# A change to a kernel

A Trainium2 kernel in raw Bass. Each change is traced through the code before it is run; then its result is given, and at the end why.

## The inputs

From the reference program:

~~~python
D_MODEL = 1024
BATCH = 1
SEQ = 1024
DEPTH = 2
CHUNK = 64
QBLOCK = 128
PLE_DIM = 256
EPS = 1e-6
NEG_INF = -1e30
MLA_HEADS = 8
MLA_NOPE = 64
MLA_ROPE = 32
MLA_V = 64
MLA_Q_LORA = 384
MLA_KV_LORA = 256
ROPE_THETA = 10000.0
CHK_HEADS = 8
CHK_DIM = 64
LEFT_CHUNKS = 8
REL_CLIP = 256
FOX_HEADS = 16
FOX_DIM = 64
MLA_WIDTH = MLA_HEADS * MLA_V
CHK_WIDTH = CHK_HEADS * CHK_DIM
FOX_WIDTH = FOX_HEADS * FOX_DIM
AB_SIZES = (MLA_Q_LORA, MLA_KV_LORA, MLA_ROPE, MLA_WIDTH, CHK_WIDTH, CHK_WIDTH, CHK_WIDTH, CHK_WIDTH)
AB_IN = sum(AB_SIZES)
FOX_SIZES = (FOX_WIDTH, FOX_WIDTH, FOX_WIDTH, FOX_WIDTH, FOX_HEADS)
FOX_IN = sum(FOX_SIZES)
N_AB = (DEPTH + 1) // 2
N_FOX = DEPTH // 2
kernel_name = 'hybrid_mla_chunkrel_fox_trunk'
_drawn_inputs = setup_inputs
def setup_inputs(seed: int = 0) -> dict:
    key = jax.random.key(seed)
    ks = jax.random.split(key, 24)
    def nrm(k, shape, scale):
        return jax.random.normal(k, shape, jnp.float32) * scale
    def gain(k, shape):
        return 1.0 + nrm(k, shape, 0.05)
    offsets = jax.random.randint(ks[2], (BATCH, 1), 0, 4096, dtype=jnp.int32)
    positions = offsets + jnp.arange(SEQ, dtype=jnp.int32)[None, :]
    return {
        'x': nrm(ks[0], (BATCH, SEQ, D_MODEL), 1.0),
        'p': nrm(ks[1], (DEPTH, BATCH, SEQ, PLE_DIM), 1.0),
        'positions': positions,
        'norm_g': gain(ks[3], (DEPTH, D_MODEL)),
        'ab_w_in': nrm(ks[4], (N_AB, D_MODEL, AB_IN), D_MODEL ** -0.5),
        'mla_q_norm': gain(ks[5], (N_AB, MLA_Q_LORA)),
        'mla_w_uq': nrm(ks[6], (N_AB, MLA_Q_LORA, MLA_HEADS * (MLA_NOPE + MLA_ROPE)), MLA_Q_LORA ** -0.5),
        'mla_kv_norm': gain(ks[7], (N_AB, MLA_KV_LORA)),
        'mla_w_ukv': nrm(ks[8], (N_AB, MLA_KV_LORA, MLA_HEADS * (MLA_NOPE + MLA_V)), MLA_KV_LORA ** -0.5),
        'mla_q_gain': gain(ks[9], (N_AB, MLA_NOPE + MLA_ROPE)),
        'mla_k_gain': gain(ks[10], (N_AB, MLA_NOPE + MLA_ROPE)),
        'chk_q_gain': gain(ks[11], (N_AB, CHK_DIM)),
        'chk_k_gain': gain(ks[12], (N_AB, CHK_DIM)),
        'chk_rel_bias': nrm(ks[13], (N_AB, CHK_HEADS, 2 * REL_CLIP + 1), 0.1),
        'ab_w_out': nrm(ks[14], (N_AB, MLA_WIDTH + CHK_WIDTH, D_MODEL), (MLA_WIDTH + CHK_WIDTH) ** -0.5),
        'fox_w_in': nrm(ks[15], (N_FOX, D_MODEL, FOX_IN), D_MODEL ** -0.5),
        'fox_b_f': 2.0 + nrm(ks[16], (N_FOX, FOX_HEADS), 0.1),
        'fox_q_gain': gain(ks[17], (N_FOX, FOX_DIM)),
        'fox_k_gain': gain(ks[18], (N_FOX, FOX_DIM)),
        'fox_w_out': nrm(ks[19], (N_FOX, FOX_WIDTH, D_MODEL), FOX_WIDTH ** -0.5),
        'pe_w': nrm(ks[20], (DEPTH, PLE_DIM, D_MODEL), PLE_DIM ** -0.5),
        'pe_gate_norm': gain(ks[21], (DEPTH, D_MODEL)),
        'pe_gate_w': nrm(ks[22], (DEPTH, D_MODEL, D_MODEL), D_MODEL ** -0.5),
    }
def setup_inputs(seed=0):
    import zlib
    import numpy as np
    out = dict(_drawn_inputs(seed))
    spreads = {}
    factors = {'norm_g': 3.229,
     'mla_q_norm': 8.0,
     'mla_kv_norm': 8.0,
     'mla_q_gain': 8.0,
     'mla_k_gain': 8.0,
     'chk_q_gain': 8.0,
     'chk_k_gain': 8.0,
     'chk_rel_bias': 8.0,
     'fox_b_f': 16.186,
     'fox_q_gain': 7.658,
     'fox_k_gain': 7.649,
     'pe_gate_norm': 23.195}
    for name, (base, spread) in spreads.items():
        noise = np.random.default_rng([zlib.crc32(name.encode()), seed]).standard_normal(out[name].shape)
        drawn = base * np.exp(spread * noise) if base else spread * noise
        out[name] = __import__('jax').numpy.asarray(drawn.astype(out[name].dtype))
    for name, factor in factors.items():
        out[name] = (out[name] * factor).astype(out[name].dtype)
    return out
~~~

## The kernel

This version passes the check below. Parts that the changes do not touch are left out, as marked.

~~~python
from contextlib import ExitStack
import numpy as np
import concourse.bass as bass
from concourse import mybir
F32 = mybir.dt.float32
F32R = mybir.dt.float32r
BF16 = mybir.dt.bfloat16
I32 = mybir.dt.int32
ALU = mybir.AluOpType
ACT = mybir.ActivationFunctionType
AX_X = mybir.AxisListType.X
AX_XY = mybir.AxisListType.XY
P = 128
D = 1024
S = 1024
KD = D // P
ST = S // P
HALF = 512
# ... lines 19 to 23 left out
HEADS = 8
NOPE, ROPE, VDIM = 64, 32, 64
QK = NOPE + ROPE
MROWS = QK + 8
QLORA, KVLORA = 384, 256
# ... lines 29 to 33 left out
CLIP = 256
FH = 16
# ... lines 36 to 42 left out
def wait(eng, sem, value):
    if isinstance(value, int) and value <= 0:
        return
    eng.wait_ge(sem, value)
def build(nc, x, p, positions, norm_g, ab_w_in, mla_q_norm, mla_w_uq, mla_kv_norm, mla_w_ukv,
# ... lines 48 to 51 left out
    def dram(name, shape):
        return nc.dram_tensor(name, shape, F32, kind="Internal").ap()
# ... lines 54 to 56 left out
    s_v = dram("s_v", [FH, P, ST, P])
    s_g = dram("s_g", [FH, 64, S])
    s_mq = dram("s_mq", [2, HEADS, QK, S])
    s_mk = dram("s_mk", [2, HEADS, QK, S])
    f_q = dram("f_q", [2, FH, 64, S])
    f_k = dram("f_k", [2, FH, 64, S])
    f_v = dram("f_v", [FH, P, ST, P])
    f_g = dram("f_g", [FH, 64, S])
    s_cum = dram("s_cum", [FH, 3, S])
    s_rel = dram("s_rel", [HEADS, 768])
# ... lines 67 to 72 stand in the diff
            self.stack, self.tag, self.numbers = stack, tag, []
        def sb(self, name, shape, dt=F32):
            return self.stack.enter_context(nc.sbuf_tensor(f"{self.tag}_{name}", shape, dt))
        def ps(self, name, shape, dt=F32):
            return self.stack.enter_context(nc.psum_tensor(f"{self.tag}_{name}", shape, dt))
        def sem(self, name):
            handle = self.stack.enter_context(nc.semaphore(f"{self.tag}_{name}"))
            self.numbers.append(handle.num)
            return handle
# ... lines 82 to 87 left out
    G = Space(top, "g")
    a_hi = G.sb("a_hi", [P, KD, S], F32R)
    a_lo = G.sb("a_lo", [P, KD, S], F32R)
    ident = G.sb("ident", [P, P])
    ident_b = G.sb("ident_b", [P, P], BF16)
    causal = G.sb("causal", [P, P], BF16)
    gcol = G.sb("gcol", [P, 6])
    b_f = G.sb("b_f", [FH, 1])
    one = G.sb("one", [P, ST])
    CHK_Q, CHK_K, FOX_Q, FOX_K, MLA_Q, MLA_K = range(6)
# ... lines 98 to 103 stand in the diff
        q, k, qx, kx = (qk_area[:, b, n, :] for n in range(4))
        if kind == "mla":
            pairs = [(q[0:QK], qs[0]), (k[0:QK], ks[0]), (qx[0:QK], qs[1]), (kx[0:QK], ks[1])]
# ... lines 107 to 111 left out
        if kind == "fox":
# ... lines 113 to 117 left out
    tail_stored = G.sem("tail_stored")
    TAIL = 2
    def first_parts(n):
        part = slice(n * HALF, (n + 1) * HALF)
        return w_raw[:, part], area[:, part], area[:, W_CAP:2 * W_CAP][:, part]
    class Weights:
        def __init__(self, sp, cap, table, early=0, ready=0):
# ... lines 125 to 189 left out
    bias_wrote = G.sem("bias_wrote")
    skewed, rows_stored = G.sem("skewed"), G.sem("rows_stored")
    def stage_ab():
        with ExitStack() as st:
# ... lines 194 to 241 left out
            rows_made = sp.sem("rows_made")
            x_sq, x_inv, x_root, x_made = sp.sem("x_sq"), sp.sem("x_inv"), sp.sem("x_root"), sp.sem("x_made")
            summed = sp.sem("summed")
            squared, inverted, rooted, scaled = (sp.sem(n) for n in ("squared", "inverted", "rooted", "scaled"))
# ... lines 246 to 271 left out
            NU = len(units)
# ... lines 273 to 353 left out
            with nc.Block() as block:
# ... lines 355 to 462 left out
                    def evacuate(u):
                        kind, c, t = units[u]
                        src = acc[:, banks[u][0]:banks[u][-1] + 1, :]
                        act.wait_ge(summed, u + 1)
                        if ("e", u) in outs_at:
                            o = outs_at["e", u]
                            slot_free(o)
                            if kind == "v":
                                nc.scalar.activation(small_of_v(staged[:, o % 4, 0:HALF], False).bitcast(F32R),
                                                     src[:, 0, 0:256].rearrange("q (c b n) -> q c b n", c=2, b=2),
                                                     ACT.Copy).then_inc(out_made, 1)
                                return
                            if kind == "g":
                                nc.scalar.activation(staged[:, o % 4, 0:HALF], src[:, 0, :], ACT.Silu).then_inc(out_made, 1)
                                return
                            heads = src.rearrange("q b (h n) -> q b h n", n=P)
                            nc.scalar.activation(small_of_v(staged[:, o % 4, :], False).bitcast(F32R), v_of(u), ACT.Copy)\
                                .then_inc(out_made, 1)
                            nc.scalar.activation(sq[:, 0:HALF].rearrange("q (b h n) -> q b h n", b=2, h=4),
                                                 heads[:, :, :, 0:NOPE], ACT.Square).then_inc(squared, 1)
                        e = norm_at[u]
                        if kind == "lq":
                            nc.scalar.activation(sq[:, 0:QLORA], src[:, 0, 0:QLORA], ACT.Square,
                                                 accum_out=ss[:, e % 4, 0:1]).then_inc(squared, 1)
                        elif kind == "lk":
                            nc.scalar.activation(kr[:, t, :], src[:, 0, KVLORA:KVLORA + ROPE], ACT.Copy)
                            nc.scalar.activation(sq[:, HALF:HALF + ROPE], src[:, 0, KVLORA:KVLORA + ROPE], ACT.Square,
                                                 accum_out=kr_ss[:, 0, t:t + 1])
                            nc.scalar.activation(sq[:, 0:KVLORA], src[:, 0, 0:KVLORA], ACT.Square,
                                                 accum_out=ss[:, e % 4, 0:1]).then_inc(squared, 1)
                        elif kind == "qk":
                            nc.scalar.activation(sq[:, 0:HALF], src[:, 0, :], ACT.Square).then_inc(squared, 1)
                        elif kind == "mq":
                            nc.scalar.activation(sq[:, 0:768].rearrange("q (b n) -> q b n", b=2), src[:, :, 0:384],
                                                 ACT.Square).then_inc(squared, 1)
                        w = 1 if kind in ("lq", "lk") else 8
                        act.wait_ge(inverted, e + 1)
                        nc.scalar.activation(root[:, e % 4, 0:w], inv[:, e % 4, 0:w], ACT.Sqrt).then_inc(rooted, 1)
# ... lines 501 to 564 left out
                def _(pe):
# ... lines 566 to 607 left out
                    def unit(u, part):
# ... lines 609 to 637 left out
                        else:
                            w_hi, w_lo = wt.halves(c)
                            block, cols = slice(n // 2 * P, (n // 2 + 1) * P), slice(n % 2 * HALF, (n % 2 + 1) * HALF)
                            for k in range(KD):
                                for w, a in ((w_hi, a_hi), (w_hi, a_lo), (w_lo, a_hi)):
                                    last = nc.tensor.matmul(dst, w[:, k, block], a[:, k, cols],
# ... lines 644 to 657 left out
                def _(dve):
# ... lines 659 to 696 left out
                    def evacuate(u):
# ... lines 698 to 700 left out
                        if kind in ("v", "mk"):
# ... lines 702 to 710 left out
                            nc.vector.tensor_tensor(small_of_v(slot, True).bitcast(F32R), src, small_of_v(slot, False),
                                                    ALU.subtract).then_inc(lo_made, 1)
# ... lines 713 to 731 left out
                        nc.vector.reciprocal(inv[:, r, 0:w], ms[:, r, 0:w]).then_inc(inverted, 1)
# ... lines 733 to 764 left out
                        else:
                            by_two = root[:, r, :].rearrange("q (b h) -> q b h", b=2).unsqueeze(3)
                            heads = row.rearrange("q (h n) -> q h n", h=8)
# ... lines 768 to 774 left out
                    def bias_row():
                        dve.wait_ge(rel_in, 16)
                        far = 639 - CLIP
# ... lines 778 to 814 left out
                    def sines():
                        dve.wait_ge(sined, 1)
                        for j in range(2):
# ... lines 818 to 820 left out
                            for a, sign in ((0, -1.0), (1, 1.0)):
                                last = nc.vector.scalar_tensor_tensor(
# ... lines 823 to 842 left out
                    nc.vector.tensor_scalar(rows_of[:, 1, :].rearrange("r (t n) -> r t n", t=ST).bitcast(F32R), diagonal, NEG,
                                            None, ALU.mult).then_inc(rows_made, 1)
                    nc.vector.tensor_copy(ident_b[:], ident[:])
                    for what, n in steps:
# ... lines 847 to 863 left out
                        elif what == "tables" and n == 2:
                            bias_row()
                            sines()
# ... lines 867 to 873 stand in the diff
        NPAIR = heads // 2
        TILES = NT * heads
        fox = kinds[0] == "fox"
        is_chk = [kinds[s // NT] == "chk" for s in range(TILES)]
        first_chk = kinds.index("chk") if "chk" in kinds else heads
        def lowest(s):
            return max(0, s % NT - BAND // P + 1) if is_chk[s] else 0
        def turned(s):
            js = list(range(lowest(s), s % NT + 1))
# ... lines 883 to 890 left out
        for hd in range(1, heads):
# ... lines 892 to 902 left out
        with ExitStack() as st:
            sp = Space(st, tag)
            q, k, qx, kx = (qk_area[:, :, n, :] for n in range(4))
            far = sp.sb("far", [P, 2, NU, 2, 2 * P])
            prob = sp.sb("prob", [P, 3, S])
            extra = None if fox else sp.sb("extra", [P, 2, BAND])
            v = sp.sb("v", [P, 2, ST, P], F32R)
            gate = sp.sb("gate", [P, 2, S])
            gi = sp.sb("gi", [P, S])
            o = sp.sb("o", [P, 2, S])
# ... lines 913 to 920 stand in the diff
            in_qk = [sp.sem("in_qk0"), sp.sem("in_qk1")]
            in_v = [sp.sem("in_v0"), sp.sem("in_v1")]
            in_g = [sp.sem("in_g0"), sp.sem("in_g1")]
            in_x = [sp.sem("in_x0"), sp.sem("in_x1")]
            scored, maxed, exped = sp.sem("scored"), sp.sem("maxed"), sp.sem("exped")
# ... lines 926 to 931 stand in the diff
            last_gi, last_gated, last_hi = sp.sem("last_gi"), sp.sem("last_gated"), sp.sem("last_hi")
            with nc.Block() as block:
                @block.sync
                def _(sync):
                    def load_v(hd):
                        b = hd % 2
                        wait(sync, pv_done, NU * (hd - 1))
                        sync.dma_start(v[:, b].bitcast(F32), v_of(hd)).then_inc(in_v[b], 16)
                    def load_extra(hd):
                        b = hd % 2
                        if hd >= first_chk + 2:
                            sync.wait_ge(maxed, NT * (hd - 1))
                        sync.dma_start(extra[:, b, :], extra_of(hd)).then_inc(in_x[b], 16)
                    def load_gate(m):
                        wait(sync, gi_done, m - 1)
                        sync.dma_start(gate[:, m % 2, :], g_of(m)).then_inc(in_g[m % 2], 16)
                    sync.wait_ge(tail_stored, 16 * TAIL * nth)
                    for hd in range(heads):
                        if hd > 0:
                            wait(sync, scored, NT * (hd - 1))
# ... lines 952 to 957 left out
                    sync.dma_start(w_raw[:, 0:KD * 256].rearrange("q (k n) -> q k n", k=KD),
                                   w_next[:, 0:256].rearrange("(k q) n -> q k n", q=P)).then_inc(pre_w, 16)
                @block.tensor
                def _(pe):
                    def score(s):
                        hd, t = divmod(s, NT)
                        b, lo = hd % 2, lowest(s)
                        mla = kinds[hd] == "mla"
                        if s == 0:
                            pe.wait_ge(pre_qk, pre_value)
                        elif t == 0:
                            pe.wait_ge(in_qk[b], qk_at[hd])
                        if s >= 2:
                            pe.wait_ge(maxed if is_chk[s - 2] else exped, s - 1)
# ... lines 972 to 978 left out
                        for m, (a, kk, r) in enumerate(terms):
# ... lines 980 to 983 left out
                            if fox and m == 0:
                                nc.tensor.matmul(dst[:, dst.shape[1] - 1, w - P:w], ident_b[:], causal[:], start=False, stop=False)
                        ins.then_inc(scored, 1)
                    def turn_p(s):
                        lo = lowest(s)
                        pe.wait_ge(exped, s + 1)
                        for n, js in enumerate(turned(s)):
                            g = piece(s) + n
                            wait(pe, pt_lo_done, g - 1)
                            for m, j in enumerate(js):
# ... lines 994 to 1005 stand in the diff
                        b = hd % 2
                        pe.wait_ge(pt_lo_done, piece(2 * uu + 2))
                        if u == 0:
                            pe.wait_ge(in_v[b], 16 * (hd // 2 + 1))
                        lo0, lo1 = lowest(2 * uu), lowest(2 * uu + 1)
                        js = list(range(lo1, 2 * u + 1)) + [2 * u + 1] + list(range(lo0, lo1))
                        terms = [(j, part) for j in js for part in (pt_hi, pt_lo)]
                        cut = len(js) // 2 * 2
                        for m, (j, part) in enumerate(terms):
                            if (m >= cut) != part_of:
                                continue
                            cols = slice(P, 2 * P) if j == 2 * u + 1 else slice(0, P) if j < lo1 else slice(0, 2 * P)
                            ins = nc.tensor.matmul(pv[:, uu % 2, 0, cols], v[:, b, j, :], part[:, u % 2, j - lo0, cols],
                                                   start=(m == 0), stop=(m == len(terms) - 1))
                        if part_of:
                            ins.then_inc(pv_done, 1)
                    for s in range(TILES + 5):
                        if s < TILES:
                            score(s)
                        if 0 <= s - 2 < TILES:
                            turn_p(s - 2)
# ... lines 1027 to 1046 stand in the diff
                            g = piece(s) + n
                            act.wait_ge(pieces_turned, g + 1)
                            wait(act, pv_done, u - 1)
                            at = js[0] - lowest(2 * u)
# ... lines 1051 to 1062 stand in the diff
                        nc.scalar.activation(a_hi[:, m, :], o[:, m % 2, :], ACT.Copy).then_inc(out_hi, 1)
                    def give_last(u):
                        cols = slice(2 * u * P, 2 * (u + 1) * P)
# ... lines 1066 to 1079 stand in the diff
                        part = s - TILES - 1
                        if 0 <= part < W_READY:
                            raw, hi, _ = first_parts(part)
                            act.wait_ge(pre_w, 16 * nth)
                            nc.scalar.activation(hi, raw, ACT.Copy).then_inc(part_hi, 1)
                @block.vector
                def _(dve):
                    def row_max(s):
                        hd, t = divmod(s, NT)
# ... lines 1089 to 1092 left out
                        if chk:
                            wait(dve, pieces_turned, piece(s - 2) if s >= 3 else 0)
                            wait(dve, exped, s - 3)
                            if t == 0:
                                dve.wait_ge(in_x[b], 16 * ((hd - first_chk) // 2 + 1))
                            nc.vector.tensor_tensor_reduce(out=in_pieces(prob[:, s % 3, :], s),
                                                           in0=in_banks(scores[:, t % 2, :], s),
                                                           in1=in_pieces(extra[:, b, BAND - n:BAND], s), scale=-1.0, scalar=BIG,
                                                           op0=ALU.add, op1=ALU.min, accum_out=r).then_inc(maxed, 1)
                            return
                        if s >= 4:
# ... lines 1104 to 1112 stand in the diff
                            g = piece(s) + n
                            dve.wait_ge(pt_hi_done, g + 1)
                            at = js[0] - lowest(2 * u)
                            where = (slice(None), u % 2, slice(at, at + len(js)), slice((s % 2) * P, (s % 2 + 1) * P))
                            nc.vector.tensor_tensor(pt_lo[where], turn[:, g % 2, 0:len(js), :], pt_hi[where].bitcast(F32),
                                                    ALU.subtract).then_inc(pt_lo_done, 1)
# ... lines 1119 to 1124 stand in the diff
                            .then_inc(o_done, 1)
                    def gate_last(u):
# ... lines 1127 to 1132 stand in the diff
                        dve.wait_ge(last_gi, u + 1)
                        dve.wait_ge(o_done, NU * (heads - 1) + u + 1)
                        nc.vector.tensor_tensor(o[:, m % 2, cols], o[:, m % 2, cols], gi[:, cols], ALU.mult)\
                            .then_inc(last_gated, 1)
                    def give_last(u):
# ... lines 1138 to 1143 stand in the diff
                        if s >= 3 and s % 2 == 1 and s - 2 < TILES:
                            invert((s - 3) // 2)
                        if 0 <= s - 2 < TILES:
                            evacuate(s - 2)
                        if s >= 6 and s % 2 == 0:
                            take_o((s - 6) // 2)
                        part = s - TILES - 1
                        if 0 <= part < W_READY:
                            raw, hi, lo = first_parts(part)
                            dve.wait_ge(part_hi, part + 1)
                            nc.vector.tensor_tensor(lo, raw, hi.bitcast(F32), ALU.subtract)
                        uu = (s - 6) // 2
                        if uu >= NU * (heads - 1):
                            if s % 2 == 0:
                                gate_last(uu % NU)
                            else:
# ... lines 1160 to 1176 stand in the diff
        with ExitStack() as st:
            sp = Space(st, tag)
            w_fox = fox_w_in[0]
            KP = PLE // P
# ... lines 1181 to 1220 left out
            squared, inverted, rooted, scaled = (sp.sem(n) for n in ("squared", "inverted", "rooted", "scaled"))
# ... lines 1222 to 1234 left out
            NU = len(units)
# ... lines 1236 to 1321 left out
            with nc.Block() as block:
# ... lines 1323 to 1390 left out
                def _(act):
                    def slot_free(o):
                        wait(act, stored[o % 4], 16 * sum(stores[o % 4:o:4]))
                    def norm(m):
                        which, n = m // 4, m % 4
                        act.wait_ge(e_added if which else added, 12 + n + 1)
                        for tt in range(2):
                            t = 2 * n + tt
                            nc.scalar.activation(sq[:].bitcast(BF16)[:, tt * D:(tt + 1) * D], h[:, t, :], ACT.Square,
                                                 accum_out=n_ss[:, 0, which * ST + t:which * ST + t + 1]).then_inc(n_sq, 1)
# ... lines 1401 to 1407 left out
                    def evacuate(u):
                        kind, c, t = units[u]
                        if kind == "o":
                            return
                        act.wait_ge(summed, u + 1)
                        src = acc[:, u % 4, :]
                        if kind == "e":
                            g = u - NO
                            wait(act, e_added, g - 1)
                            nc.scalar.activation(gt[:, g % 2, :], src, ACT.Sigmoid).then_inc(gate_done, 1)
                        elif kind == "qk":
                            e = norm_at[u]
                            nc.scalar.activation(sq[:, 0:HALF], src, ACT.Square).then_inc(squared, 1)
                            act.wait_ge(inverted, e + 1)
                            nc.scalar.activation(root[:, e % 4, :], inv[:, e % 4, :], ACT.Sqrt).then_inc(rooted, 1)
                        else:
                            o = outs_at["e", u]
                            slot_free(o)
                            if c == V0:
                                nc.scalar.activation(f_tok[:, t, :], src[:, 256:256 + FH], ACT.Copy).then_inc(f_copied, 1)
                            if kind == "v":
                                nc.scalar.activation(small_of_v(staged[:, o % 4, :], False).bitcast(F32R),
                                                     src[:, 0:256].rearrange("q (c b n) -> q c b n", c=2, b=2),
                                                     ACT.Copy).then_inc(out_made, 1)
                            else:
                                nc.scalar.activation(staged[:, o % 4, :], src, ACT.Silu).then_inc(out_made, 1)
# ... lines 1434 to 1484 left out
                def _(pe):
# ... lines 1486 to 1489 left out
                    def norm_turn(n):
                        pe.wait_ge(n_made, n + 1)
                        for i in range(2):
                            j = jobs_at["nt", n] + i
                            tp_ready(j)
                            for k in range(4):
                                last = nc.tensor.transpose(tp[:, j % 2, k * P:(k + 1) * P],
                                                           ub[:, n % 4, (4 * i + k) * P:(4 * i + k + 1) * P], ident[:])
                            last.then_inc(turned, 1)
                    def p_turn(n):
# ... lines 1500 to 1503 left out
                        for k in range(KP):
                            for tt in range(2):
                                last = nc.tensor.transpose(tp[:, j % 2, (2 * k + tt) * P:(2 * k + tt + 1) * P],
                                                           pr[:, 2 * n + tt, k * P:(k + 1) * P], ident[:])
                        last.then_inc(turned, 1)
                    def turn(u):
# ... lines 1510 to 1513 left out
                        for hp in range(2):
                            for tt in range(2):
                                last = nc.tensor.transpose(tp[:, j % 2, (2 * hp + tt) * P:(2 * hp + tt + 1) * P],
                                                           rows[:, tt, hp * P:(hp + 1) * P], ident[:])
                        last.then_inc(turned, 1)
                    def f_turn():
                        pe.wait_ge(f_copied, ST)
                        for i in range(2):
                            j = jobs_at["f", 0] + i
                            tp_ready(j)
                            for t in range(4):
                                last = nc.tensor.transpose(tp[0:FH, j % 2, t * P:(t + 1) * P], f_tok[:, 4 * i + t, :], ident[:])
                            last.then_inc(turned, 1)
                    def tokens(dst, c, t, m_hi, m_lo, k0, kt, n, by_parts=False):
                        w_hi, w_lo = wt.halves(c)
                        for k in range(kt):
                            if by_parts and k % 2 == 0:
                                wait(pe, wt.lo_done, k // 2 + 1 - W_READY)
                            for a, w in ((m_hi, w_hi), (m_hi, w_lo), (m_lo, w_hi)):
                                last = nc.tensor.matmul(dst, a[:, k, t * P:(t + 1) * P], w[:, k0 + k, 0:n],
# ... lines 1534 to 1536 left out
                    def unit(u, part):
# ... lines 1538 to 1545 left out
                        if kind in ("o", "e", "qk"):
# ... lines 1547 to 1550 left out
                            last = tokens(dst[:, cols], c, 2 * n + part, a_hi, a_lo, 0, KD, 256, u == 0 and part == 0)
                            if kind == "e":
                                if part == 0:
                                    wait(pe, gated, u - NO - 1)
                                last = tokens(pacc[:, u % 2, cols], c, 2 * n + part, p_hi, p_lo, KD, KP, 256)
                            if part == 0:
                                return
                        elif kind == "v":
                            last = tokens(dst[:, 0:table[c][1]], c, n, a_hi, a_lo, 0, KD, table[c][1])
                        else:
                            w_hi, w_lo = wt.halves(c)
                            block, cols = slice(n // 2 * P, (n // 2 + 1) * P), slice(n % 2 * HALF, (n % 2 + 1) * HALF)
                            for k in range(KD):
                                for w, a in ((w_hi, a_hi), (w_hi, a_lo), (w_lo, a_hi)):
                                    last = nc.tensor.matmul(dst, w[:, k, block], a[:, k, cols],
                                                            start=(k == 0 and w is w_hi and a is a_hi),
                                                            stop=(k == KD - 1 and w is w_lo))
                        last.then_inc(summed, 1)
# ... lines 1569 to 1582 left out
                def _(dve):
# ... lines 1584 to 1588 left out
                    def norm(m):
# ... lines 1590 to 1593 left out
                        nc.vector.reciprocal(n_ss[:, 2, at], n_ss[:, 1, at]).then_inc(n_inv, 1)
# ... lines 1595 to 1603 left out
                    def split(s, lo, src, hi):
                        dve.wait_ge(tp_hi, s + 1)
                        nc.vector.tensor_tensor(lo, src, hi.bitcast(F32), ALU.subtract).then_inc(tp_lo, 1)
                    def turn(u):
# ... lines 1608 to 1611 left out
                        nc.vector.scalar_tensor_tensor(out=staged_lo[:, o % 4, :], in0=tp[:, j % 2, :],
                                                       scalar=gcol[:, at:at + 1], in1=staged[:, o % 4, :], op0=ALU.mult,
                                                       op1=ALU.subtract).then_inc(lo_made, 1)
                    def evacuate(u):
                        kind, c, t = units[u]
                        rows = slice(2 * t, 2 * t + 2)
                        if kind == "v":
                            o = outs_at["e", u]
                            dve.wait_ge(out_made, o + 1)
                            nc.vector.tensor_tensor(small_of_v(staged[:, o % 4, :], True).bitcast(F32R),
                                                    acc[:, u % 4, 0:256].rearrange("q (c b n) -> q c b n", c=2, b=2),
                                                    small_of_v(staged[:, o % 4, :], False), ALU.subtract)\
                                .then_inc(lo_made, 1)
                        if kind == "o":
                            dve.wait_ge(summed, u + 1)
                            if c == O0:
                                dve.wait_ge(h_in[t], 16)
                            at = h[:, rows, 256 * c:256 * (c + 1)]
                            nc.vector.tensor_tensor(at, two(acc, u % 4), at, ALU.add).then_inc(added, 1)
                        elif kind == "e":
                            g = u - NO
                            dve.wait_ge(gate_done, g + 1)
                            nc.vector.tensor_tensor(gt[:, g % 2, :], pacc[:, u % 2, :], gt[:, g % 2, :], ALU.mult)\
                                .then_inc(gated, 1)
                            dve.wait_ge(gated, g + 1)
                            at = h[:, rows, 256 * (c - E0):256 * (c - E0 + 1)]
                            nc.vector.tensor_tensor(at, at, two(gt, g % 2), ALU.add).then_inc(e_added, 1)
                        elif kind == "qk":
                            e = norm_at[u]
                            r = e % 4
                            dve.wait_ge(squared, e + 1)
                            link(nc.vector.tensor_reduce(ss[:, r, :], sq[:, 0:HALF].rearrange("q (h n) -> q h n", h=8),
                                                         AX_X, ALU.add))
                            link(nc.vector.tensor_scalar(ms[:, r, :], ss[:, r, :], 1.0 / FD, EPS, ALU.mult, ALU.add))
                            nc.vector.reciprocal(inv[:, r, :], ms[:, r, :]).then_inc(inverted, 1)
                            dve.wait_ge(rooted, e + 1)
                            if e >= 2:
                                dve.wait_ge(turned, jobs_at["t", order_of_norm[e - 2]] + 1)
                            nc.vector.tensor_tensor(y[:, e % 2, :].rearrange("q (h n) -> q h n", h=8),
                                                    acc[:, u % 4, :].rearrange("q (h n) -> q h n", h=8),
                                                    root[:, r, :].unsqueeze(2).to_broadcast([P, 8, FD]), ALU.mult)\
                                .then_inc(scaled, 1)
                    def sum_gates(part):
# ... lines 1655 to 1659 left out
                        elif part == 3:
                            dve.wait_ge(f_act, 3)
                            dve.wait_ge(f_dve, 1)
                            nc.vector.tensor_tensor(e, e, z, ALU.subtract).then_inc(f_dve, 1)
# ... lines 1664 to 1670 left out
                        elif part == 6:
                            dve.wait_ge(f_dve, 4)
                            nc.vector.tensor_tensor(neg_cum, neg_cum, c_hi, ALU.subtract).then_inc(f_dve, 1)
# ... lines 1674 to 1676 left out
                        elif part == 8:
                            dve.wait_ge(f_dve, 6)
                            nc.vector.tensor_tensor(neg_cum, neg_cum, c_mid, ALU.subtract).then_inc(f_dve, 1)
# ... lines 1680 to 1704 left out
    def part(src, at=0):
        return lambda n: src[n + at]
    def split_head(src):
        return lambda n: src[:, n]
    with top, nc.allow_non_contiguous_dma(reason="gains, a column each"):
        pairs_g = s_g.rearrange("(c h) q n -> c (h q) n", h=2)
        pairs_fg = f_g.rearrange("(c h) q n -> c (h q) n", h=2)
        stage_ab()
# ... lines 1713 to 1722 stand in the diff
        "fox_w_in", "fox_b_f", "fox_q_gain", "fox_k_gain", "fox_w_out", "pe_w", "pe_gate_norm", "pe_gate_w"]
def kernel(**inputs):
    import concourse.bacc as bacc
# ... lines 1726 to 1737 left out
~~~

## The check

Each version is built for the chip and then run in the instruction-level simulator with its race detector on. The run must end, and the outputs must be finite and agree with the reference within bounds. A version can fail by a data race, a semaphore race, a deadlock, NaN or inf, wrong values, a read of memory that it has not written, or a refusal by the build. The simulator fills memory that was never written with NaN and refuses most reads of bytes that still belong to an earlier tile.

## Change 1, to the kernel above

~~~diff
--- before.py
+++ after.py
@@ -67,6 +67,7 @@
     s_rep = dram("s_rep", [HEADS, P, 768])
     m_chunk = dram("m_chunk", [2, ST, S])
     m_ones = dram("m_ones", [3, S])
+    s_inv = dram("s_inv", [FH, S])
     s_bias = dram("s_bias", [HEADS, P, BAND])
     class Space:
         def __init__(self, stack, tag):
@@ -98,6 +99,7 @@
     area = G.sb("area", [P, 12 * S], F32R)
     w_raw = G.sb("w_raw", [P, 3 * S])
     pre_qk, pre_w = G.sem("pre_qk"), G.sem("pre_w")
+    inv_out, inv_in = G.sem("inv_out"), G.sem("inv_in")
     qk_area = area[:, 0:8 * S].rearrange("r (b i n) -> r b i n", b=2, i=4)
     QK_LOADS = {"mla": 7, "chk": 6, "fox": 8}
     def load_qk(sync, kind, b, qs, ks, extra, come):
@@ -867,7 +869,7 @@
                         elif what == "tables":
                             roped()
             sp.end()
-    def stage_attention(tag, kinds, q_of, k_of, v_of, g_of, extra_of, pre_value, w_next, nth):
+    def stage_attention(tag, kinds, q_of, k_of, v_of, g_of, extra_of, pre_value, w_next, nth, inv_from):
         NT = ST
         NU = NT // 2
         heads = len(kinds)
@@ -913,8 +915,9 @@
             pt_hi = area[:, 8 * S:12 * S].rearrange("q (u j n) -> q u j n", u=2, j=S // P)
             pt_lo = sp.sb("pt_lo", [P, 2, S // P, 2 * P], F32R)
             neg_max = sp.sb("neg_max", [P, 4])
-            total = sp.sb("total", [P, 4, 2])
-            inverse = sp.sb("inverse", [P, 4, 2])
+            total = sp.sb("total", [P, 2, NT])
+            inverse = sp.sb("inverse", [P, 2, P])
+            inv_rows = sp.sb("inv_rows", [NT, 2, P])
             scores = sp.ps("scores", [P, 2, S])
             turn = sp.ps("turn", [P, 2, 4, P])
             pv = sp.ps("pv", [P, 2, 2, 2 * P])
@@ -926,6 +929,7 @@
             pieces_turned = sp.sem("pieces_turned")
             pt_hi_done, pt_lo_done = sp.sem("pt_hi_done"), sp.sem("pt_lo_done")
             inverted, spread, pv_done = sp.sem("inverted"), sp.sem("spread"), sp.sem("pv_done")
+            inv_turned, rows_made = sp.sem("inv_turned"), sp.sem("rows_made")
             far_done, gi_done, o_done = sp.sem("far_done"), sp.sem("gi_done"), sp.sem("o_done")
             gated, out_hi, out_lo = sp.sem("gated"), sp.sem("out_hi"), sp.sem("out_lo")
             part_hi = sp.sem("part_hi")
@@ -994,12 +998,15 @@
                                 last = nc.tensor.transpose(turn[:, g % 2, m, :], prob[:, s % 3, (j - lo) * P:(j - lo + 1) * P],
                                                            ident[:])
                             last.then_inc(pieces_turned, 1)
-                    def spread_sums(uu):
-                        wait(pe, o_done, uu - 1)
-                        pe.wait_ge(inverted, uu + 1)
+                    def turn_inverse(hd):
+                        pe.wait_ge(inverted, hd + 1)
+                        nc.tensor.transpose(pv[:, (NU - 1) % 2, 1, 0:P], inverse[:, hd % 2, :], ident[:]).then_inc(inv_turned, 1)
+                    def spread_sums(u):
+                        pe.wait_ge(inverted, heads + u)
                         for i in range(2):
-                            last = nc.tensor.transpose(pv[:, uu % 2, 1, i * P:(i + 1) * P],
-                                                       inverse[:, uu % 4, i:i + 1].to_broadcast([P, P]), ident[:])
+                            last = nc.tensor.transpose(pv[:, u % 2, 1, i * P:(i + 1) * P],
+                                                       inverse[:, (heads - 1) % 2, 2 * u + i:2 * u + i + 1].to_broadcast([P, P]),
+                                                       ident[:])
                         last.then_inc(spread, 1)
                     def times_v(uu, part_of):
                         hd, u = divmod(uu, NU)
@@ -1027,20 +1034,27 @@
                         if s >= 5 and s % 2 == 1:
                             times_v((s - 5) // 2, True)
                         if 4 <= s < TILES + 4 and s % 2 == 0:
-                            spread_sums((s - 4) // 2)
-                            times_v((s - 4) // 2, False)
+                            uu = (s - 4) // 2
+                            wait(pe, o_done, uu - 1)
+                            if uu >= NU * (heads - 1):
+                                spread_sums(uu % NU)
+                            elif uu % NU == NU - 1:
+                                turn_inverse(uu // NU)
+                            times_v(uu, False)
                 @block.scalar
                 def _(act):
                     def exp(s):
                         t, chk = s % NT, is_chk[s]
                         act.wait_ge(maxed, s + 1)
+                        if t == 0:
+                            wait(act, inverted, s // NT - 1)
                         if not chk:
                             wait(act, pieces_turned, piece(s - 2) if s >= 3 else 0)
                         p = in_pieces(prob[:, s % 3, :], s)
                         src = p if chk else in_banks(scores[:, t % 2, :], s)
                         nc.scalar.activation(p, src, ACT.Exp, bias=neg_max[:, s % 4:s % 4 + 1],
                                              scale=-1.0 if chk else 1.0,
-                                             accum_out=total[:, s // 2 % 4, s % 2:s % 2 + 1]).then_inc(exped, 1)
+                                             accum_out=total[:, s // NT % 2, t:t + 1]).then_inc(exped, 1)
                     def evacuate(s):
                         u = s // 2
                         for n, js in enumerate(turned(s)):
@@ -1051,12 +1065,15 @@
                             nc.scalar.activation(pt_hi[:, u % 2, at:at + len(js), (s % 2) * P:(s % 2 + 1) * P],
                                                  turn[:, g % 2, 0:len(js), :], ACT.Copy).then_inc(pt_hi_done, 1)
                     def take_far(uu):
-                        b, m = uu // NU % 2, uu // (2 * NU)
+                        b, m, u = uu // NU % 2, uu // (2 * NU), uu % NU
+                        last = uu >= NU * (heads - 1)
                         act.wait_ge(pv_done, uu + 1)
-                        act.wait_ge(spread, uu + 1)
+                        if last:
+                            act.wait_ge(spread, u + 1)
                         if uu % (2 * NU) == 0:
                             wait(act, out_lo, m - 1)
-                        nc.scalar.activation(far[64 * b:64 * b + 64, m % 2, uu % NU], pv[64 - 64 * b:P - 64 * b, uu % 2],
+                        what = slice(0, 2 if last else 1)
+                        nc.scalar.activation(far[64 * b:64 * b + 64, m % 2, u, what], pv[64 - 64 * b:P - 64 * b, uu % 2, what],
                                              ACT.Copy).then_inc(far_done, 1)
                     def give(m):
                         act.wait_ge(gated, m + 1)
@@ -1066,14 +1083,14 @@
                         act.wait_ge(last_gated, u + 1)
                         nc.scalar.activation(a_hi[:, NPAIR - 1, cols], o[:, (NPAIR - 1) % 2, cols], ACT.Copy).then_inc(last_hi, 1)
                     for s in range(TILES + 6):
+                        if 0 <= s - 2 < TILES:
+                            evacuate(s - 2)
                         if s >= 6 and s % 2 == 0:
                             take_far((s - 6) // 2)
-                        if 0 <= s - 2 < TILES:
-                            evacuate(s - 2)
                         if s < TILES:
                             exp(s)
                         m = s // (2 * NT) - 1
-                        if s % (2 * NT) == 9 and 0 <= m < NPAIR - 1:
+                        if s % (2 * NT) == 12 and 0 <= m < NPAIR - 1:
                             give(m)
                         if s % 2 == 1 and (s - 7) // 2 >= NU * (heads - 1):
                             give_last((s - 7) // 2 % NU)
@@ -1104,9 +1121,16 @@
                             dve.wait_ge(exped, s - 3)
                         nc.vector.tensor_reduce(r, in_banks(scores[:, t % 2, :], s), AX_XY, ALU.max, negate=True).then_inc(maxed, 1)
                     def invert(uu):
+                        hd, u = divmod(uu, NU)
+                        b = hd % 2
+                        tiles = slice(0, NT)
+                        if hd == heads - 1:
+                            tiles = slice(2 * u, 2 * u + 2)
+                        elif u < NU - 1:
+                            return
                         dve.wait_ge(exped, 2 * uu + 2)
-                        wait(dve, spread, uu - 3)
-                        nc.vector.reciprocal(inverse[:, uu % 4, :], total[:, uu % 4, :]).then_inc(inverted, 1)
+                        wait(dve, inv_turned, hd - 1)
+                        nc.vector.reciprocal(inverse[:, b, tiles], total[:, b, tiles]).then_inc(inverted, 1)
                     def evacuate(s):
                         u = s // 2
                         for n, js in enumerate(turned(s)):
@@ -1119,6 +1143,12 @@
                     def take_o(uu):
                         hd, u = divmod(uu, NU)
                         b, m = hd % 2, hd // 2
+                        if u == NU - 1 and hd < heads - 1:
+                            dve.wait_ge(pv_done, uu + 1)
+                            dve.wait_ge(inv_turned, hd + 1)
+                            wait(dve, inv_out, 16 * (inv_from + hd - 1))
+                            dve.wait_ge(far_done, uu + 1)
+                            nc.vector.tensor_copy(inv_rows[:, b, :], pv[0:NT, uu % 2, 1, 0:P]).then_inc(rows_made, 1)
                         r, cols = slice(64 * b, 64 * b + 64), slice(2 * u * P, 2 * (u + 1) * P)
                         dve.wait_ge(far_done, uu + 1)
                         nc.vector.tensor_tensor(o[r, m % 2, cols], pv[r, uu % 2, 0, :], far[r, m % 2, u, 0, :], ALU.add)\
@@ -1127,6 +1157,7 @@
                         m, cols = NPAIR - 1, slice(2 * u * P, 2 * (u + 1) * P)
                         if u == 0:
                             dve.wait_ge(in_g[m % 2], 16 * (m // 2 + 1))
+                            dve.wait_ge(inv_in, 16 * (inv_from + heads - 1))
                             wait(dve, gated, m)
                         nc.vector.tensor_tensor(gi[:, cols], gate[:, m % 2, cols], far[:, m % 2, u, 1, :], ALU.mult)\
                             .then_inc(last_gi, 1)
@@ -1138,6 +1169,7 @@
                         m, cols = NPAIR - 1, slice(2 * u * P, 2 * (u + 1) * P)
                         dve.wait_ge(last_hi, u + 1)
                         nc.vector.tensor_tensor(a_lo[:, m, cols], o[:, m % 2, cols], a_hi[:, m, cols].bitcast(F32), ALU.subtract)
+                    nc.vector.memset(inverse[:], 0.0)
                     for s in range(TILES + 6):
                         if s < TILES:
                             row_max(s)
@@ -1160,17 +1192,33 @@
                                 give_last(uu % NU)
                 @block.gpsimd
                 def _(pool):
+                    def spread_inverse(hd):
+                        b, m = hd % 2, hd // 2
+                        pool.wait_ge(rows_made, hd + 1)
+                        pool.dma_start(s_inv[hd].rearrange("(t q) -> t q", q=P), inv_rows[:, b, :]).then_inc(inv_out, 16)
+                        pool.wait_ge(inv_out, 16 * (inv_from + hd + 1))
+                        wait(pool, gi_done, m - 1)
+                        pool.dma_start(far[64 * b:64 * b + 64, m % 2, :, 1, :],
+                                       s_inv[hd:hd + 1].rearrange("o (u n) -> o u n", u=NU).to_broadcast([64, NU, 2 * P]))\
+                            .then_inc(inv_in, 16)
+                    def small_parts(m):
+                        pool.wait_ge(out_hi, m + 1)
+                        nc.gpsimd.tensor_tensor(a_lo[:, m, :], o[:, m % 2, :], a_hi[:, m, :].bitcast(F32), ALU.subtract).then_inc(out_lo, 1)
                     for m in range(NPAIR - 1):
+                        spread_inverse(2 * m)
+                        if m > 0:
+                            small_parts(m - 1)
+                        spread_inverse(2 * m + 1)
                         pool.wait_ge(in_g[m % 2], 16 * (m // 2 + 1))
-                        pool.wait_ge(far_done, 2 * NU * (m + 1))
+                        pool.wait_ge(inv_in, 16 * (inv_from + 2 * m + 2))
                         wait(pool, gated, m)
                         nc.gpsimd.tensor_tensor(in_units(gi[:]), in_units(gate[:, m % 2, :]), far[:, m % 2, :, 1, :], ALU.mult)\
                             .then_inc(gi_done, 1)
                         pool.wait_ge(gi_done, m + 1)
                         pool.wait_ge(o_done, 2 * NU * (m + 1))
                         nc.gpsimd.tensor_tensor(o[:, m % 2, :], o[:, m % 2, :], gi[:], ALU.mult).then_inc(gated, 1)
-                        pool.wait_ge(out_hi, m + 1)
-                        nc.gpsimd.tensor_tensor(a_lo[:, m, :], o[:, m % 2, :], a_hi[:, m, :].bitcast(F32), ALU.subtract).then_inc(out_lo, 1)
+                    spread_inverse(heads - 2)
+                    small_parts(NPAIR - 2)
             sp.end()
     def stage_oe(tag, layer, w_out, residual):
         more = layer == 0
@@ -1713,10 +1761,10 @@
         mq, mk, cq, ck = (split_head(src) for src in (s_mq, s_mk, s_q, s_k))
         stage_attention("ab", ["mla"] * HEADS + ["chk"] * HEADS,
                         lambda n: mq(n) if n < HEADS else cq(n - HEADS), lambda n: mk(n) if n < HEADS else ck(n - HEADS),
-                        part(s_v), part(pairs_g), part(s_bias, -HEADS), 16 * QK_LOADS["mla"], ab_w_out[0], 1)
+                        part(s_v), part(pairs_g), part(s_bias, -HEADS), 16 * QK_LOADS["mla"], ab_w_out[0], 1, 0)
         stage_oe("m", 0, ab_w_out[0], x[0].rearrange("(t q) n -> t q n", q=P))
         stage_attention("fox", ["fox"] * FH, split_head(f_q), split_head(f_k), part(f_v), part(pairs_fg), part(s_cum),
-                        16 * (QK_LOADS["mla"] + QK_LOADS["fox"]), fox_w_out[0], 2)
+                        16 * (QK_LOADS["mla"] + QK_LOADS["fox"]), fox_w_out[0], 2, FH - 1)
         stage_oe("t", 1, fox_w_out[0], s_h)
 _INS = ["x", "p", "positions", "norm_g", "ab_w_in", "mla_q_norm", "mla_w_uq", "mla_kv_norm", "mla_w_ukv",
         "mla_q_gain", "mla_k_gain", "chk_q_gain", "chk_k_gain", "chk_rel_bias", "ab_w_out",
~~~

### Trace

**1. Hunks in order.**
- DRAM row buffer `s_inv` [16, 1024].
- Top-level semaphores `inv_out`, `inv_in`.
- New parameter `inv_from`: 0, then `FH - 1` = 15.
- `total` becomes [P,2,8], `inverse` [P,2,128]; new `inv_rows` [8,2,128]; semaphores `inv_turned`, `rows_made`.
- PE: `turn_inverse` for each head but the last, `spread_sums` for the last head only, and the `o_done` wait moves out to the loop.
- ACT: `exp` waits on `inverted` and has a new accumulator address; `take_far` copies one or two rows; `evacuate` moves ahead of `take_far`; `give` moves from 9 to 12.
- DVE: `invert` per head, a copy in `take_o`, an `inv_in` wait in `gate_last`, a memset of `inverse`.
- Pool: DMA out and broadcast back, `small_parts` delayed, `far_done` wait removed.

**2. Space.** NT=8, NU=4, heads=16, TILES=128. Top level: a_hi+a_lo 65536, small tiles 1084, area 49152, w_raw 12288, giving 128060 B. Attention: far 16384, prob 12288, extra 5120 (BAND is left out; 640 fits `far = 639 - CLIP`), v 8192, gate 8192, gi 4096, o 8192, pt_lo 16384, neg_max 16, total 64, inverse 1024, inv_rows 1024, giving 80976 B. The sum is 209036 against about 212992 usable (the Trainium skill's SBUF page: 224 KiB less 16 KiB of scratch). It fits with 3.9 KB spare, and padding of a few tiles does not use that up.

**3. Names.** `sp.sem("rows_made")` also exists in `stage_ab`. Could the tags collide? Both stages already create `inverted` through their own Space, so equal tags would have clashed before. No clash.

**4. `total` reuse.** Head hd writes `total[:, hd%2, t]`. At t=0 ACT waits for `inverted` ≥ hd-1, which is the reciprocal of head hd-2. Head 2 waits 1 and head 15 waits 14. That reciprocal runs in DVE iteration 8(hd-2)+9 = 8hd-7, before tile 8hd. The reciprocal reads eight written columns after `exped` ≥ 8(hd+1).

**5. `inverted` counts.** Heads 0..14 give 15 increments; the last head gives four. `turn_inverse(hd)` waits hd+1; `spread_sums(u)` waits 16+u, which is 15 plus u+1. Exact.

**6. `inverse` contents.** The transpose reads all 128 columns, of which only 8 come from the reciprocal. Is the rest NaN? `nc.vector.memset(inverse[:], 0.0)` runs first on DVE. The first reciprocal waits for `exped`, which follows `maxed`, raised by DVE instructions issued behind the memset in its strict FIFO; PE then waits for `inverted`. Zeros are in place. Overwrite: `wait(dve, inv_turned, hd - 1)` covers head hd-2; for head 15 it is 14, covering head 13. In the last head, later reciprocals write columns 2u, 2u+1, while spread u-1 reads others.

**7. PSUM bank.** `pv[:, x]` is 2x256 fp32, exactly one bank. `turn_inverse` writes `pv[:, 1, 1, 0:P]` for u=3, after `wait(pe, o_done, uu - 1)`, so the bank's former reader is done. `times_v(uu, False)` follows; its start clears written-bits, not data, so the transposed rows survive. The preceding group ended at odd s, so no open sum is cut. Does DVE's copy meet ACT in the bank? The copy follows `dve.wait_ge(far_done, uu + 1)` and `pv_done`; the next PE write needs the `o_done` raised after it. No collision.

**8. Layout.** Row t, column q of the transpose is inverse[q,t]; it goes to s_inv[hd, 128t+q]. Reading back as (u n) with n=256 gives query 256u+n, the order of `far[..., u, 1, :]`. Shapes are [64,4,256] on both sides. Partitions 64b belong to head hd, as `take_far` had them.

**9. `inv_rows` and `inv_out`.** DVE waits 16(inv_from+hd-1) before rewriting slot b: the store of hd-2. Could store hd-1 supply part of that count? Pool issues store hd-1 only after itself waiting for 16(inv_from+hd-1). So no. The DMA that reads `s_inv` follows a full count on its store. Stage one ends at 15 stores, matching `inv_from` 15.

**10. `inv_in`.** Loads 2m and 2m+1 share one semaphore, and partial counts of DMAs in flight on one semaphore can mix. Pool's wait is 16(inv_from+2m+2), all loads issued so far; DVE's wait is 16(inv_from+15), all of the stage. Only the whole total satisfies each.

**11. `far` row 1.** The DMA write waits for `gi_done` ≥ m-1, the reader in pair m-2; for m=7 it is 6. The last head's rows are written by ACT, whose unit 56 waited for `out_lo` ≥ 6, behind gi of pair 5. `take_far` otherwise writes row 0 only, disjoint from the DMA. The dropped pool wait on `far_done` guarded row 1, now guarded by `inv_in`; row 0 is consumed through `o_done`. `gate_last(0)` waits for `inv_in`, and its `take_o` waited for `far_done` for the upper half.

**12. Deadlock through `give`.** `give(0)` sits at s=28 and needs gating of pair 0: head 1's `take_o(7)` at DVE s=20. That is earlier. `give(6)` at s=124 needs `take_o(55)` at s=116. Pool then goes spread(2m), small_parts(m-1). `take_far(8m)` at s=16m+6 needs small_parts(m-2), behind rows of head 2m-2 at s=16m-4 and `give(m-2)` at s=16m-4. In that iteration ACT runs `take_far(8m-5)` before `give`, so DVE can make the rows. For m=7: 118 against 108. Final: spread(14) needs `take_o(59)` at 124, and DVE first waits for it at 126. No cycle.

**13. ACT reorder.** `evacuate(s-2)` needs PE's turn of s-2. That needs DVE splits of at most the same tile, which precede `take_o` of that iteration, and `o_done` from iteration s-2. Neither needs `take_far((s-6)/2)`. The pv wait is `pv_done` ≥ u-1, the same count `take_far` needs. Free.

**14. `o` reuse.** `take_o` of pair m is behind `far_done`, behind `out_lo` ≥ m-1, behind `out_hi`. The later `give` and `small_parts` remain inside that chain. Sync's `load_gate` position is left out; gi now depends on take_o of the pair's second head, at the same tile as before.

**15. Operands.** Pool touches SBUF only and its DMAs have no PSUM side; the copy is DVE reading one PSUM input; fp32 throughout. Legal.

**16. Weighing.** No fault was found. The riskiest access is the broadcast DMA into `far` row 1, closed by `wait(pool, gi_done, m - 1)` and the full-total `inv_in` waits. Residual doubt rests on SBUF space and unseen lines. The forecast is that it passes.

Verdict before the run: it passes the check (chance of passing: 88 in 100).

### Result

The version passed the check. It also gave the right result on a Trainium2 chip.

## Why change 1 passed

A near version failed with a data race:

~~~text
PsumBankConflict: PSUM bank conflict (core 0): DVE READ(ab_pv) and the earlier Activation READ(ab_pv) both use PSUM bank 7, partitions 0-31, and nothing orders them: the earlier instruction is Activation instruction #325 and engine DVE is only synchronized with Activation instructions through #324.
Prior Instruction I-7234 : ACT Activation wait:S[ab_pv_done]>=8 out=[dt.float32@ab_far_set+263680:[[4096, 64], [1, 256]]] in=[dt.float32@ab_pv_set+512:[[1024, 64], [1, 256]], 0, 1, 0] func=ActivationFunctionType.Copy  update:S[ab_far_done]++1
[cut]
~~~

From that version to this one:

~~~diff
--- before.py
+++ after.py
@@ -1148,4 +1148,5 @@
                             dve.wait_ge(inv_turned, hd + 1)
                             wait(dve, inv_out, 16 * (inv_from + hd - 1))
+                            dve.wait_ge(far_done, uu + 1)
                             nc.vector.tensor_copy(inv_rows[:, b, :], pv[0:NT, uu % 2, 1, 0:P]).then_inc(rows_made, 1)
                         r, cols = slice(64 * b, 64 * b + 64), slice(2 * u * P, 2 * (u + 1) * P)
~~~

The easiest break is the new DVE copy of the transposed reciprocals out of `pv[0:NT, uu % 2, 1, 0:P]`. In an odd head, `take_far` has ACT read `pv[64 - 64 * b:P - 64 * b, uu % 2, what]`, which for b = 1 is partitions 0-63 of the same bank. The two read different columns, but `pv[:, x]` is 512 fp32, one whole bank. The PSUM page of the Trainium skill states the rule: two engines may not access one bank and quadrant at once, reads against reads included.

`pv_done` does not order them, since it releases ACT as well as DVE. `dve.wait_ge(far_done, uu + 1)` before `tensor_copy` does, because `far_done` rises when ACT's copy completes.

The near version lacks only that line. Its message names an Activation read of `ab_pv` with `wait:S[ab_pv_done]>=8` and `update:S[ab_far_done]++1`: unit 7, head 1, input at element 512, the second bank. DVE is synchronized one Activation instruction short, through #324 instead of #325. Unit 3 of head 0 does not meet it: there ACT reads partitions 64-127 and DVE 0-7. The last head makes no such copy. After the copy, `o_done` holds back PE's next write to that bank.

The trace in hindsight. The forecast was right. Step 7 decides it: it puts the copy behind `far_done` and recognises one shared bank, though it does not say that only odd heads put both reads in quadrant 0. Step 16 ranks the broadcast into `far` as riskiest, while the near failure lay at step 7's line.

Step 13 is false in "`o_done` from iteration s-2": for even s, PE's last wait before that turn asks for (s-8)/2, reached by `take_o` in DVE iteration s-4. The conclusion stands.

Step 2 took 640 for BAND, which is not printed, and guessed about padding; the build settles that it fits. Step 14 left the position of `load_gate` open; the passing run found no fault there. The counts of steps 4, 5, 9, 10, 11 and 12 recount correctly.

To carry over. When a change adds an engine's read of a PSUM bank that another engine also reads, compare bank and 32-partition quadrant for both head parities, and require a wait on the other reader's completion; a shared wait on the producer orders neither reader against the other.
